# A change to a kernel

A Trainium2 kernel in raw Bass. Each change is traced through the code before it is run; then its result is given, and at the end why.

## The inputs

From the reference program:

~~~python
D_MODEL = 1024
BATCH = 1
SEQ = 512
DEPTH = 2
N_MIXERS = 4
D_FF = 2816
NORM_EPS = 1e-6
N_SUBLAYERS = 3
N_ADA = 3 * N_SUBLAYERS
POOL_WINDOWS = (2, 4, 8, 16)
POOL_GROUP = D_MODEL // len(POOL_WINDOWS)
POOL_MAX_W = max(POOL_WINDOWS)
FOX_HEADS = 16
FOX_HEAD_DIM = D_MODEL // FOX_HEADS
FOX_BLOCK = 128
S5_GROUP = 16
S5_GROUPS = D_MODEL // S5_GROUP
S5_STATE = 64
S5_DT_MIN = 1e-3
S5_DT_MAX = 1e-1
CONV_WIDTH = 3
LAYERS_PER_MIXER = tuple(len(range(m, DEPTH, N_MIXERS)) for m in range(N_MIXERS))
HEAD_DIM = 64
A_HEADS = 8
B_HEADS = 4
DILATED_CONFIGS = ((128, 1), (512, 4), (2048, 16))
MAX_WINDOW = 2048
Q_BLOCK = 128
A_WIDTH = A_HEADS * HEAD_DIM
B_QK_WIDTH = B_HEADS * 2 * HEAD_DIM
B_V_WIDTH = B_HEADS * 2 * HEAD_DIM
ATTN_IN = 3 * A_WIDTH + 2 * B_QK_WIDTH + B_V_WIDTH
ATTN_OUT = A_WIDTH + B_V_WIDTH
ATTN_SPLITS = (A_WIDTH, 2 * A_WIDTH, 3 * A_WIDTH, 3 * A_WIDTH + B_QK_WIDTH, 3 * A_WIDTH + 2 * B_QK_WIDTH)
LRU_WIDTH = D_MODEL
LRU_BLOCKS = 8
def setup_inputs(seed=0):
    out = dict(first_inputs(seed))
    for name, value in second_inputs(seed + 1).items():
        if name != "x":
            out[name + "_2"] = value
    return out
def setup_inputs(seed=0):
    import zlib
    import numpy as np
    out = dict(_drawn_inputs(seed))
    spreads = {}
    factors = {'norm_g': 3.893,
     'pool_scale': 3.228,
     'fox_q_gain': 8.0,
     'fox_k_gain': 8.0,
     'attn_norm_2': 3.626,
     'a_q_norm_2': 32.708,
     'a_k_norm_2': 40.372,
     'b_q_norm_2': 7.292,
     'b_k_norm_2': 7.352,
     'b_sub_norm_2': 157.857,
     'b_lam_q1_2': 32.448,
     'b_lam_k1_2': 200.0,
     'rec_norm_2': 20.439,
     'rec_conv_b_2': 13.783,
     'rec_gate_a_b_2': 58.646,
     'rec_gate_x_b_2': 57.278,
     'ffn_norm_2': 18.45,
     'ffn_conv_b_2': 31.924}
    for name, (base, spread) in spreads.items():
        noise = np.random.default_rng([zlib.crc32(name.encode()), seed]).standard_normal(out[name].shape)
        drawn = base * np.exp(spread * noise) if base else spread * noise
        out[name] = __import__('jax').numpy.asarray(drawn.astype(out[name].dtype))
    for name, factor in factors.items():
        out[name] = (out[name] * factor).astype(out[name].dtype)
    return out
~~~

## The kernel

This version passes the check below. Parts that the changes do not touch are left out, as marked.

~~~python
from contextlib import ExitStack
import numpy as np
import concourse.bass as bass
from concourse import mybir
F32, F32R, BF16, I32 = mybir.dt.float32, mybir.dt.float32r, mybir.dt.bfloat16, mybir.dt.int32
ALU = mybir.AluOpType
ACT = mybir.ActivationFunctionType
S, D, KT = 512, 1024, 8
DFF, FFN2 = 2816, 3072
NSUB = 6
ADA = 3 * D
EPS = 1e-6
RING = 4
HEADS, HD = 16, 64
MASKED = -1e30
RSQRT_SEED = float(0x5F3759DF)
# ... lines 17 to 30 stand in the diff
    NCOL += _w
# ... lines 32 to 50 stand in the diff
    seq.append(("finish", {}))
    at = dict(c=0, g=0, n=0, x=0, e=0, cv=0, q=0, a=0, o=0)
    plan = []
    for kind, f in seq:
        st = dict(f, kind=kind, **at)
        plan.append(st)
        add = dict(c=0, g=0, n=0, x=0, e=0, cv=0, q=0, a=0, o=0)
# ... lines 58 to 61 left out
        elif kind == "ffn":
            for ng, nt in f["halves"]:
                add["c"] += 4 * ng + nt
                add["g"] += ng + 2
                add["e"] += ng
                add["x"] += 6
# ... lines 68 to 74 stand in the diff
            add.update(g=1, a=HEADS, o=KT - 1)
        elif kind == "project":
            add.update(c=8, g=2, x=6)
        elif kind == "rec":
# ... lines 79 to 83 left out
    for st, after in zip(plan, plan[1:] + [None]):
# ... lines 85 to 88 left out
def build(nc, A, out, upto=None):
    plan, NCH = make_plan(upto)
    ctx = ExitStack()
    with ctx:
        def sb(name, shape, dt=F32, at=None):
            return (at or ctx).enter_context(nc.sbuf_tensor(name, shape, dt))
        def sem(name):
            return ctx.enter_context(nc.semaphore(name))
        raw = sb("raw", [128, RING, 1024])
        wh = sb("wh", [128, RING, 1024], F32R)
        wl = sb("wl", [128, RING, 1024], F32R)
        X = sb("X", [128, KT, S])
        HH = sb("HH", [128, KT, S], F32R)
        HL = sb("HL", [128, KT, S], F32R)
        with ExitStack() as hidden:
            AH = sb("AH", [128, 12, S], F32R, hidden)
            AL = sb("AL", [128, 12, S], F32R, hidden)
        arena = sb("arena", [128, 12 * 1024])
        acc = sb("acc", [128, 2, ADA])
        piece = sb("piece", [128, 2, PIECE])
        with ExitStack() as temps:
            WK = sb("WK", [128, 4, S], F32, temps)
# ... lines 111 to 117 stand in the diff
        par = sb("par", [128, NCOL])
        ident = sb("ident", [128, 128])
        identb = sb("identb", [128, 128], BF16)
        maskb = sb("maskb", [128, 128], BF16)
# ... lines 122 to 124 left out
        mod = sb("mod", [128, NSUB, 24])
# ... lines 126 to 128 left out
        lam = sb("lam", [128, 8])
# ... lines 130 to 133 left out
        QB = arena[:, 0:4096].rearrange("p (k t) -> p k t", k=KT)
        KB = arena[:, 4096:8192].rearrange("p (k t) -> p k t", k=KT)
        VB = arena[:, 8192:12288].rearrange("p (k c) -> p k c", k=4)
        XIN = QB.rearrange("p k t -> p (k t)").rearrange("p (a c) -> p a c", a=4)
# ... lines 138 to 154 stand in the diff
            o = (4096 if t < 4 else 10240) + 512 * (t % 4)
            return arena[:, o:o + 512]
        def lru_i(t):
# ... lines 158 to 166 left out
        PS = [ctx.enter_context(nc.psum_tensor(f"PS{i}", [128, 4, 512], F32)) for i in range(2)]
        def attend_bank(b, g):
            return PS[(g + b // 4) % 2][:, b % 4, :]
        negcum = nc.dram_tensor("negcum", (HEADS, S), F32, kind="Internal").ap()
        raw_full = [sem(f"raw_full{r}") for r in range(RING)]
        ada0_in = [sem(f"ada0_in{i}") for i in range(4)]
        piece_in = [sem(f"piece_in{i}") for i in range(2)]
# ... lines 174 to 181 stand in the diff
            "xt_done", "x_ready", "sq_ready", "sq_added", "sq_used", "mean_ready"))
        seed_ready, root_ready, rb_ready = (sem(n) for n in (
            "seed_ready", "root_ready", "rb_ready"))
        ht_done, hh_done, h_ready, vec_step, act_step = (sem(n) for n in (
            "ht_done", "hh_done", "h_ready", "vec_step", "act_step"))
        gate_act, act_hi, a_ready, conv_base, tap_done, prod = (sem(n) for n in (
            "gate_act", "act_hi", "a_ready", "conv_base", "tap_done", "prod"))
        qk_square, qk_stat, qk_var, qk_root, qk_done, v_half = (sem(n) for n in (
            "qk_square", "qk_stat", "qk_var", "qk_root", "qk_done", "v_half"))
        f_neg, f_exp, cum_done, cum_out = (sem(n) for n in (
            "f_neg", "f_exp", "cum_done", "cum_out"))
        score_done, s_ready, p_ready, tr_done, pt_act, pt_vec = (sem(n) for n in (
            "score_done", "s_ready", "p_ready", "tr_done", "pt_act", "pt_vec"))
        pv_done, pv_read, sub_normed, o_turned, o_hi, o_ready = (sem(n) for n in (
# ... lines 196 to 203 stand in the diff
            "gate_used", "gates_done", "tanh_done", "exp_done", "t_read", "root_done"))
        ix_done, y_done, gelu_ready, y_prod, y_hi = (sem(n) for n in (
            "ix_done", "y_done", "gelu_ready", "y_prod", "y_hi"))
        out_rows, out_vec, out_act, out_done = (sem(n) for n in (
            "out_rows", "out_vec", "out_act", "out_done"))
        def P(name, i=0, n=1):
            c = COL[name] + i
            return par[:, c:c + n]
        def attn_scales(fox):
            return [0, 0, 1, 1] if fox else [2, 3, 4, 5]
        def qk_dst(fox, i):
            if fox:
                return (QB if i < 2 else KB)[:, 4 * (i % 2):4 * (i % 2) + 4, :]
            return (QB if i % 2 == 0 else KB)[:, 4 * (i // 2):4 * (i // 2) + 4, :]
# ... lines 218 to 227 stand in the diff
            for k in range(KT):
                if k >= 4:
                    sp.wait_ge(ada0_step, k - 3)
                sp.dma_start(ADA0[:, k % 4, :], A["ada_w"][0, k * 128:(k + 1) * 128, 0:2 * D]).then_inc(ada0_in[k % 4], 16)
# ... lines 232 to 244 left out
            rows = out[0].rearrange("(a p) c -> p a c", p=128)
            sp.wait_ge(out_rows, 1)
            sp.dma_start(rows[:, :, 0:512], XOUT[:, :, 0:512]).then_inc(out_done, 16)
            for a in range(4):
                sp.wait_ge(out_vec if a % 2 else out_act, a // 2 + 1)
                sp.dma_start(rows[:, a, 512:D], XOUT[:, a, 512:D]).then_inc(out_done, 16)
            sp.wait_ge(out_done, 80)
        @block.gpsimd
        def _(pl):
            pl.memset(ones[:, :], 1.0).then_inc(const_done, 1)
# ... lines 255 to 261 stand in the diff
            def load_piece(m):
                if m >= 2:
                    pl.wait_ge(pool_step, 2 * (m - 1))
# ... lines 265 to 271 left out
            for m, (s, k, c, n) in enumerate(pieces):
# ... lines 273 to 275 left out
                pl.wait_ge(piece_in[m % 2], 16 * (m // 2 + 1))
                pl.tensor_tensor(w, w, cond[:, k:k + 1].broadcast_to((128, n)), ALU.mult).then_inc(pool_step, 1)
                pl.wait_ge(pool_step, 2 * m + 1)
                if k == 0:
                    pl.tensor_copy(a, w).then_inc(pool_step, 1)
                else:
                    pl.tensor_tensor(a, a, w, ALU.add).then_inc(pool_step, 1)
                if k == KT - 1 and c + n == ADA:
                    pl.wait_ge(pool_step, 2 * m + 2)
# ... lines 285 to 299 stand in the diff
                        pl.wait_ge(cum_done, 1)
                        pl.dma_start(negcum, HT[0:HEADS, 0, :]).then_inc(cum_out, 16)
                        pl.wait_ge(cum_out, 16)
                    for h in range(HEADS):
                        a = st["a"] + h
                        if h >= 2:
                            pl.wait_ge(s_ready, 4 * (a - 1))
                        elif h == 0:
                            pl.wait_ge(qk_done, 2 * (st["q"]))
# ... lines 309 to 325 left out
        def _(act):
            at = dict(split=0)
            F = nc.scalar.activation
# ... lines 329 to 334 left out
            def split_until(n):
                while at["split"] < min(n, NCH):
                    split(at["split"])
                    at["split"] += 1
# ... lines 339 to 349 left out
            def square(nm, k):
                n = nm["n"]
                if k % 4 < 3:
                    act.wait_ge(x_ready, nm["x"] - 6 + (k // 4) * 3 + k % 4 + 1)
                else:
                    act.wait_ge(bank_free, nm["g"] - 1 + k // 4)
                if 3 <= k <= 6:
                    act.wait_ge(sq_added, 6 * n + k - 2)
                slot = SUM_SLOT if k == 0 else LAST_SLOT if k == 7 else (k - 1) % 2
                F(WK[:, slot, :], X[:, k, :], ACT.Square).then_inc(sq_ready, 1)
            def tilewise_tail(st, c, nt):
                nm = st["next"]
                for t in range(4):
                    split_until(c + chunks_to(nt, t) + RING - 1)
                    if nm:
                        for k in (range(4) if t == 0 else ()):
                            square(nm, k)
                        square(nm, 4 + t)
                if not nm:
                    split_until(c + nt // 2 + RING)
# ... lines 370 to 377 left out
            def hidden_group(st, e, g, c_end, cv, j, dt, it):
# ... lines 379 to 392 left out
                if st["conv"] is None:
                    act.wait_ge(bank_free, g + 1 + it * 2)
                else:
                    act.wait_ge(prod, cv + 1 + it * 2)
                dst = AH[:, dt:dt + 2, :] if isinstance(dt, int) else AH[:, bass.ds(dt, 2), :]
                F(dst, PR[:, :, :], ACT.Copy).then_inc(act_hi, 1)
            for st in plan:
                kind, c, g = st["kind"], st["c"], st["g"]
                if kind == "norm":
                    n = st["n"]
                    act.wait_ge(mean_ready, n + 1)
# ... lines 404 to 426 stand in the diff
                    for ng, nt in st["halves"]:
                        pairs = ng // 2
# ... lines 429 to 441 left out
                        for half in range(2):
                            if half == 1 and c + nt // 2 == c_last:
                                tilewise_tail(st, c, nt)
                            else:
                                split_until(c + nt // 2 + RING)
# ... lines 447 to 454 stand in the diff
                elif kind == "attproj":
                    if st["fox"]:
                        split_until(c + 1 + RING)
                        act.wait_ge(f_neg, 1)
                        F(WK[0:HEADS, 1, :], WK[0:HEADS, 0, :], ACT.Exp).then_inc(f_exp, 1)
                        act.wait_ge(cum_done, 1)
                        c, g = c + 1, g + 1
                    for i in range(4):
# ... lines 463 to 465 left out
                        dst = qk_dst(st["fox"], i)
# ... lines 467 to 585 left out
        def _(dve):
            at = dict(split=0, step=0)
            TT, TS, STT = nc.vector.tensor_tensor, nc.vector.tensor_scalar, nc.vector.scalar_tensor_tensor
            def link(ins):
                at["step"] += 1
                ins.then_inc(vec_step, 1)
                dve.wait_ge(vec_step, at["step"])
# ... lines 593 to 596 left out
            def split_until(n):
                while at["split"] < min(n, NCH):
                    split(at["split"])
                    at["split"] += 1
# ... lines 601 to 625 left out
            link(nc.vector.tensor_tensor_reduce(WK[:, 0, 0:64], P("lam", 0, 64), P("lam", 64, 64), 1.0, 0.0,
                                                ALU.mult, ALU.add, lam[:, 0:1]))
            nc.vector.tensor_tensor_reduce(WK[:, 0, 64:128], P("lam", 128, 64), P("lam", 192, 64), 1.0, 0.0,
                                           ALU.mult, ALU.add, lam[:, 1:2]).then_inc(lam_dot, 1)
# ... lines 630 to 640 left out
            def add_out(st, g, c_end, first, gate):
                dve.wait_ge(chunk_used, c_end)
                for t in range(4):
                    k = first + t
                    x, p = X[:, k, :], PS[g % 2][:, t, :]
                    if gate is None:
                        ins = TT(x, p, x, ALU.add)
                    else:
                        ins = STT(x, p, gate[:, k:k + 1], x, ALU.mult, ALU.add)
                    ins.then_inc(x_ready if t < 3 else bank_free, 1)
# ... lines 651 to 658 left out
            def add_square(nm, k):
                dve.wait_ge(sq_ready, 8 * nm["n"] + k + 1)
                if k > 1:
                    dve.wait_ge(sq_added, 6 * nm["n"] + k - 1)
                TT(WK[:, SUM_SLOT, :], WK[:, SUM_SLOT, :], WK[:, (k - 1) % 2, :], ALU.add).then_inc(sq_added, 1)
            def modulation(nm, i, g=None):
                s, ps = nm["s"], PS[(nm["g"] if g is None else g) % 2]
                dve.wait_ge(ada_sum, 2 * s + 1 + i)
                if i == 0:
                    link(TT(mod[:, s, 0:16], ps[:, 1, 0:16], P("adab", 24 * s, 16), ALU.add))
                    link(STT(mod[:, s, 8:16], mod[:, s, 8:16], 1.0, P("ng", KT * s, KT), ALU.add, ALU.mult))
                else:
                    gate = mod[:, s, 16:24]
                    half = 1.0 if s % 3 == 1 else 0.5
                    link(TT(gate, ps[:, 1, 16:24], P("adab", 24 * s + 16, 8), ALU.add))
                    link(TS(gate, gate, half, half, ALU.mult, ALU.add))
                    if s == 1:
                        link(TT(gate, gate, P("pscale", 0, KT), ALU.mult))
                if g is not None:
                    dve.sem_inc(gate_read, 1)
            def tilewise_tail(st, c, g, nt, gate):
                nm = st["next"]
                for t in range(4):
                    split_until(c + chunks_to(nt, t) + RING - 1)
                    dve.wait_ge(chunk_used, c + chunks_to(nt, t))
                    k = 4 + t
                    x, p = X[:, k, :], PS[g % 2][:, t, :]
                    if gate is None:
                        ins = TT(x, p, x, ALU.add)
                    else:
                        ins = STT(x, p, gate[:, k:k + 1], x, ALU.mult, ALU.add)
                    ins.then_inc(x_ready if t < 3 else bank_free, 1)
                    if nm:
                        if t == 0:
                            for i in (1, 2, 3):
                                add_square(nm, i)
                        elif t == 1 and nm["s"] is not None:
                            modulation(nm, 0)
                        if t < 3:
                            add_square(nm, k)
                    if st is plan[-2] and t == 1:
                        dve.wait_ge(xt_done, KT + 1)
                        nc.vector.tensor_copy(XOUT[:, :, 0:512], PS[(g + 1) % 2][:, :, :]).then_inc(out_rows, 1)
                if not nm:
                    split_until(c + nt // 2 + RING)
            def head_scores(a, i, fox, g):
# ... lines 705 to 707 left out
                for bk, qts in ((0, (0, 2)), (1, (1,)), (2, (3,))):
                    dve.wait_ge(score_done, 3 * a + bk + 1)
                    for qt in qts:
                        w, o = 128 * (qt + 1), (128 if qt == 2 else 0)
                        bias = TB[:, a % 2, 0:w] if fox else TB[:, a % 2, SEG[qt]:SEG[qt + 1]]
# ... lines 713 to 715 left out
            def hidden_group(st, e, g, cv, j, dt, it):
# ... lines 717 to 720 left out
                else:
                    for tap in (1, 0):
                        sh = 2 - tap
# ... lines 724 to 736 left out
                dst, hi = ((AL[:, dt:dt + 2, :], AH[:, dt:dt + 2, :]) if isinstance(dt, int) else
                           (AL[:, bass.ds(dt, 2), :], AH[:, bass.ds(dt, 2), :]))
                TT(dst, PR[:, :, :], hi.bitcast(F32), ALU.subtract).then_inc(a_ready, 1)
            for st in plan:
# ... lines 741 to 749 left out
                elif kind == "norm":
                    n, s, ps = st["n"], st["s"], PS[g % 2]
                    dve.wait_ge(sq_used, n + 1)
                    TS(st4[:, 0, :], ps[:, 0, 0:4], 1.0 / D, EPS, ALU.mult, ALU.add).then_inc(mean_ready, 1)
# ... lines 754 to 757 left out
                    STT(y, t_, 1.5, y, ALU.add, ALU.mult).then_inc(root_ready, 1)
                    if s == 0:
                        for k in range(5, KT):
                            ada0(k)
                        split_until(2)
# ... lines 763 to 770 stand in the diff
                        hh = HH[:, k, :].bitcast(F32)
                        if s is not None:
                            STT(HL[:, k, :], HT[:, k % 2, :], mod[:, s, k:k + 1], hh, ALU.add, ALU.subtract)\
# ... lines 774 to 810 stand in the diff
                        STT(HT[:, k % 2, :], X[:, k, :], gain, ps[:, 2, :], ALU.mult, ALU.mult)\
                            .then_inc(ht_done if k < 7 else bank_free, 1)
                        if k >= 1:
                            finish_tile(k - 1)
                        if k == 2 and s:
# ... lines 816 to 823 stand in the diff
                    c_last = c + sum(4 * ng + nt for ng, nt in st["halves"])
                    for ng, nt in st["halves"]:
# ... lines 826 to 839 left out
                        for half in range(2):
                            if half == 1 and c + nt // 2 == c_last:
                                tilewise_tail(st, c, g, nt, gate)
                            else:
                                split_until(c + nt // 2 + RING)
                                if st["gate"] == 0 and early and half == 0:
                                    modulation(dict(s=0), 1, g + 1)
                                add_out(st, g, c + nt // 2, 4 * half, gate)
# ... lines 848 to 857 stand in the diff
                    add_out(st, g, c + 4, 0, gate)
                    tilewise_tail(st, c + 4, g + 1, 8, gate)
                elif kind == "attproj":
                    if st["fox"]:
                        split_until(c + 1 + RING)
                        dve.wait_ge(chunk_used, c + 1)
                        z, e_, w, m = (WK[0:HEADS, i, :] for i in (0, 1, 2, 3))
                        p, zz, mn = SG[0:HEADS, 0, :], SG[0:HEADS, 1, :], PR[0:HEADS, 0, :]
                        TS(mn, PS[g % 2][0:HEADS, 0, :], P("bf")[0:HEADS, :], None, ALU.add).then_inc(bank_free, 1)
                        dve.wait_ge(bank_free, g + 1)
# ... lines 868 to 876 left out
                    for i in range(4):
# ... lines 878 to 880 left out
                        dst = qk_dst(st["fox"], i)
                        gain = gains[:, attn_scales(st["fox"])[i]:attn_scales(st["fox"])[i] + 1]
# ... lines 883 to 906 left out
                elif kind == "attend":
                    a0, fox = st["a"], st["fox"]
                    for i in range(HEADS + 4):
# ... lines 910 to 924 left out
                        if 0 <= h < HEADS:
                            W = 128 if wide else 64
# ... lines 927 to 1036 left out
        def _(pe):
# ... lines 1038 to 1065 left out
            def group(c, g, n, tiles, ready=None, inserts=None, dc=0, dg=0, swap=False):
                if g >= 2:
                    pe.wait_ge(bank_free, dg + (g - 1))
                for k in range(n):
                    lo_after = None
                    for s_, v in (ready(k) if ready else ()):
                        if k == 0 and s_ is h_ready and not swap:
                            lo_after = (s_, v)
                            pe.wait_ge(hh_done, v)
                        else:
                            pe.wait_ge(s_, v)
                    unit(c + k // 2, k % 2, g, lambda j: tiles(k, j), k == 0, k == n - 1, dc, swap, lo_after)
                    if inserts and k in inserts:
                        inserts[k]()
            def ada_sums(nm, i0, i1, g=None):
                s = nm["s"]
                if s == 0 and i0 == 0:
                    pe.wait_ge(ada0_step, KT)
                else:
                    pe.wait_ge(ada_ready, s + 1)
                sums = PS[(nm["g"] if g is None else g) % 2][:, 1, :]
                for i in range(i0, i1):
                    mm = MM(sums[:, i:i + 1], acc[:, s % 2, 128 * i:128 * i + 128], ones[:, 0:1], start=True, stop=True)
                if i1 in (16, 24):
                    mm.then_inc(ada_sum, 1)
# ... lines 1091 to 1094 left out
            def square_sums(nm, slot):
                if slot == SUM_SLOT:
                    pe.wait_ge(sq_added, 6 * nm["n"] + 6)
                else:
                    pe.wait_ge(sq_ready, 8 * nm["n"] + 8)
                for a in range(4):
                    mm = MM(PS[nm["g"] % 2][:, 0, a:a + 1], WK[:, slot, 128 * a:128 * a + 128], ones[:, 0:1],
                            start=(slot == SUM_SLOT and a == 0), stop=(slot == LAST_SLOT), skip_group_check=True)
                if slot == LAST_SLOT:
                    mm.then_inc(sq_used, 1)
# ... lines 1105 to 1112 left out
            def tilewise(st, c, g, nt, operand, ready=None):
                nm = st["next"]
                pe.wait_ge(bank_free, g - 1)
                for b in range(4 * nt):
                    j, k, r = b // nt, b % nt, (c + b // 8) % RING
                    if b % 8 == 0:
                        pe.wait_ge(lo_done, c + b // 8 + 1)
                    if nm and b == (2 * nt if nt > 2 else 4 * nt - 1):
                        pe.wait_ge(bank_free, nm["g"] - 1)
                        if nm["s"] is not None:
                            ada_sums(nm, 0, 16)
                    if st is plan[-2] and b == 2 * nt:
                        turn_back(g + 1, 0)
                    if nm and nt > 2 and b == 4 * nt - 2:
                        square_sums(nm, SUM_SLOT)
                    if ready and k == 0:
                        pe.wait_ge(*ready(j))
                    xh, xl = operand(j, k)
                    w = slice(128 * (b % 8), 128 * (b % 8) + 128)
                    for i, (l, x) in enumerate(((wh[:, r, w], xh), (wh[:, r, w], xl), (wl[:, r, w], xh))):
                        mm = MM(PS[g % 2][:, j, :], l, x, start=(k == 0 and i == 0), stop=(k == nt - 1 and i == 2))
                    if b % 8 == 7:
                        mm.then_inc(chunk_used, 1)
                if nm and nt == 2:
                    square_sums(nm, SUM_SLOT)
# ... lines 1138 to 1167 left out
            for st in plan:
                kind, c, g, n = st["kind"], st["c"], st["g"], st["n"]
                h_ready_at = lambda k: [(h_ready, 8 * n - 8 + k + 1)]
                if kind == "start":
                    pe.wait_ge(x_in, 16)
                    for k in range(KT):
                        for a in range(4):
                            mm = nc.tensor.transpose(PS[k // 4][:, k % 4, 128 * a:128 * a + 128],
                                                     XIN[:, a, 128 * k:128 * k + 128], ident[:, :])
                        mm.then_inc(xt_done, 1)
                elif kind == "norm":
                    ps, s = PS[g % 2], st["s"]
# ... lines 1180 to 1191 left out
                    for a in range(4):
                        mm = MM(ps[:, 2, 128 * a:128 * a + 128], st4[:, 1, a:a + 1].broadcast_to((128, 128)), ident[:, :],
# ... lines 1194 to 1198 left out
                elif kind == "ffn":
                    e = st["e"]
                    c_last = c + sum(4 * ng + nt for ng, nt in st["halves"])
                    for ng, nt in st["halves"]:
# ... lines 1203 to 1212 left out
                        for half in range(2):
                            if st["gate"] == 0 and early and half == 1:
                                pe.wait_ge(bank_free, g - 1)
                                ada_sums(dict(s=0), 16, 24, g)
                                pe.wait_ge(gate_read, 1)
                            if half == 1 and c + nt // 2 == c_last:
                                tilewise(st, c, g, nt, lambda j, k: (AH[:, k, :], AL[:, k, :]))
                            else:
                                group(c, g, nt, a_tile, (lambda k: [(a_ready, e + k // 2 + 2)]))
# ... lines 1222 to 1232 stand in the diff
                        def go():
                            pe.wait_ge(qk_square, idx + 1)
                            MM(PS[gq % 2][:, t, :], bones[:, :], WK[:, t, :], start=True, stop=True).then_inc(qk_stat, 1)
                        return go
                    if st["fox"]:
                        pe.wait_ge(bank_free, g - 1)
                        for k in range(KT):
                            pe.wait_ge(h_ready, 8 * n - 8 + k + 1)
                            if k == 0:
                                pe.wait_ge(lo_done, c + 1)
                            w = slice(128 * k, 128 * k + 128)
                            r = c % RING
                            for i, (l, x) in enumerate(((wh[:, r, w], HH[:, k, :]), (wh[:, r, w], HL[:, k, :]),
                                                        (wl[:, r, w], HH[:, k, :]))):
                                mm = MM(PS[g % 2][:, 0, :], l, x, start=(k == 0 and i == 0), stop=(k == KT - 1 and i == 2))
# ... lines 1248 to 1266 left out
                elif kind == "attend":
                    a0, fox = st["a"], st["fox"]
                    pe.wait_ge(bank_free, g)
                    blocks = [(qt, kt) for qt in QORDER for kt in range(qt + 1)]
                    for i in range(HEADS + 2):
# ... lines 1272 to 1275 left out
                        if 2 <= i <= HEADS + 1:
                            b, h = a - 2, i - 2
                            wide = not fox and h >= 8
                            W = 128 if wide else 64
# ... lines 1280 to 1284 left out
                            for m, (qt, kt) in enumerate(blocks):
                                mm = MM(attend_bank(7, g)[:, W * qt:W * qt + W], PTS[:, m, :], VB[:, kt, col:col + W],
# ... lines 1287 to 1333 left out
def _pack(inp):
    f = {k: np.asarray(v) for k, v in inp.items()}
    units = []
    def rows(w, k):
        return w[128 * k:128 * k + 128]
# ... lines 1339 to 1342 left out
    def tilewise(w, c):
        nk = w.shape[0] // 128
        blocks = [rows(w, k)[:, c + 128 * j:c + 128 * j + 128] for j in range(4) for k in range(nk)]
        for i in range(0, len(blocks), 4):
            units.append(np.concatenate(blocks[i:i + 4], 1))
    def project(w):
        dense(w, (0,))
        tilewise(w, 512)
    def ffn(w_in, w_out, halves):
        width, g0, k0 = w_in.shape[1] // 2, 0, 0
        for ng, nt in halves:
# ... lines 1354 to 1358 left out
            part = w_out[128 * k0:128 * (k0 + nt)]
# ... lines 1360 to 1362 left out
            else:
                dense(part, (512,))
            g0, k0 = g0 + ng, k0 + nt
    h1, h2 = [(6, 12), (5, 10)], [(6, 12), (6, 12)]
# ... lines 1367 to 1375 stand in the diff
    forget[:, :, :HEADS] = fx[:, 3 * D:].reshape(KT, 128, HEADS).transpose(1, 0, 2)
    units += [forget.reshape(128, 1024)[:, :512], forget.reshape(128, 1024)[:, 512:]]
    dense(fx, range(0, 3 * D, 512))
    project(f["fox_w_o"][0])
# ... lines 1380 to 1386 left out
    for half in range(2):
# ... lines 1388 to 1390 left out
    project(f["rec_w_out_2"][0])
    ffn(f["ffn_w_up_2"][1], f["ffn_w_down_2"][1], h2)
    n = len(units) // 2
# ... lines 1394 to 1400 stand in the diff
    def cols(v):
        return np.asarray(v).reshape(-1, 128).T
# ... lines 1403 to 1409 left out
    for n_, k_ in (("fq", "fox_q_gain"), ("fk", "fox_k_gain"), ("aq", "a_q_norm_2"), ("ak", "a_k_norm_2"),
                   ("bq", "b_q_norm_2"), ("bk", "b_k_norm_2")):
# ... lines 1412 to 1421 left out
    gb = np.stack([f["rec_gate_a_b_2"][0], f["rec_gate_x_b_2"][0]]).reshape(2, KT, 128)
    put("gbias", gb.transpose(2, 1, 0).reshape(128, KT * 2))
# ... lines 1424 to 1431 stand in the diff
    mask = np.where(np.arange(128)[:, None] >= np.arange(128)[None], 0, MASKED).astype(np.float32)
    bones = np.kron(np.eye(2), np.ones((64, 64))).astype(np.float32)
    dist = np.arange(S)[:, None] - np.arange(S)[None]
    causal = dist >= 0
    count = (causal & (dist <= 128)) * 1 + (causal & (dist % 4 == 0)) + (causal & (dist % 16 == 0))
# ... lines 1437 to 1444 left out
def kernel(**inputs):
    import concourse.bacc as _bacc
    from concourse.bass_utils import run_bass_kernel_spmd as _run
    stream, params = _pack(inputs)
# ... lines 1449 to 1452 left out
    A = {n: nc.dram_tensor("in_" + n, a.shape, mybir.dt.from_np(a.dtype), kind="ExternalInput").ap()
# ... lines 1454 to 1458 left out
~~~

## The check

Each version is built for the chip and then run in the instruction-level simulator with its race detector on. The run must end, and the outputs must be finite and agree with the reference within bounds. A version can fail by a data race, a semaphore race, a deadlock, NaN or inf, wrong values, a read of memory that it has not written, or a refusal by the build. The simulator fills memory that was never written with NaN and refuses most reads of bytes that still belong to an earlier tile.

## Change 1, to the kernel above

~~~diff
--- before.py
+++ after.py
@@ -17,14 +17,15 @@
 SEG = [0, 128, 384, 768, 1280]
 QORDER = (0, 2, 1, 3)
 SUM_SLOT, LAST_SLOT = 3, 2
-POOL_ORDER = (4, 5, 6, 7, 0, 1, 2, 3)
+BAND = 144
+NBAND = 4 * 2 * BAND
 PIECE = 768
 NPIECE = ADA // PIECE
 LOG1P = [1 / 3, 1 / 5, 1 / 7, 1 / 9, 1 / 11, 1 / 13, 1 / 15]
 _COLS = [("c", KT), ("adab", NSUB * 24), ("ng", NSUB * KT), ("pscale", KT), ("attn_norm", KT), ("rec_norm", KT),
          ("ffn_norm", 2 * KT), ("fq", 1), ("fk", 1), ("aq", 1), ("ak", 1), ("bq", 1), ("bk", 1), ("bsub", 1),
          ("bf", 1), ("ffnconv", 2 * 12 * 4 * 4), ("recconv", KT * 5), ("gbias", KT * 2), ("aparam", KT),
-         ("lam", 256), ("invc", 64)]
+         ("lam", 256)]
 COL, NCOL = {}, 0
 for _n, _w in _COLS:
     COL[_n] = NCOL
@@ -32,19 +33,19 @@
 def make_plan(upto=None):
     seq = [("start", {})]
     for s in range(NSUB):
-        seq.append(("norm", dict(s=s, pool=(s == 1))))
+        seq.append(("norm", dict(s=s)))
         if s == 1:
             seq.append(("poolmix", dict(s=s)))
         elif s == 4:
             seq += [("attproj", dict(fox=True)), ("attend", dict(fox=True)), ("project", dict(gate=s, src="attend"))]
         else:
             seq.append(("ffn", dict(gate=s, conv=None, halves=[(6, 12), (5, 10)])))
-    seq += [("norm", dict(s=None, gain="attn_norm", gcol=0, pool=False)), ("attproj", dict(fox=False)),
+    seq += [("norm", dict(s=None, gain="attn_norm", gcol=0)), ("attproj", dict(fox=False)),
             ("attend", dict(fox=False)), ("project", dict(gate=None, src="attend")),
-            ("norm", dict(s=None, gain="ffn_norm", gcol=0, pool=False)),
+            ("norm", dict(s=None, gain="ffn_norm", gcol=0)),
             ("ffn", dict(gate=None, conv=0, halves=[(6, 12), (6, 12)])),
-            ("norm", dict(s=None, gain="rec_norm", gcol=0, pool=False)), ("rec", {}), ("project", dict(gate=None, src="rec")),
-            ("norm", dict(s=None, gain="ffn_norm", gcol=KT, pool=False)),
+            ("norm", dict(s=None, gain="rec_norm", gcol=0)), ("rec", {}), ("project", dict(gate=None, src="rec")),
+            ("norm", dict(s=None, gain="ffn_norm", gcol=KT)),
             ("ffn", dict(gate=None, conv=1, halves=[(6, 12), (6, 12)]))]
     if upto is not None:
         seq = seq[:upto]
@@ -68,7 +69,7 @@
                 if f["conv"] is not None:
                     add["cv"] += ng
         elif kind == "poolmix":
-            add.update(c=2, g=2, x=6)
+            add.update(c=2, g=4, x=6)
         elif kind == "attproj":
             add.update(c=24 + f["fox"], g=6 + f["fox"], q=4)
         elif kind == "attend":
@@ -111,7 +112,7 @@
             SG = sb("SG", [128, 2, S], F32, temps)
             PR = sb("PR", [128, 2, S], F32, temps)
             HT = sb("HT", [128, 2, S], F32, temps)
-            sb("spare", [128, 1280], F32, temps)
+            bands = sb("bands", [128, 1280], F32, temps)
         SP_ = sb("SP_", [128, 2, 1280])
         PTS = sb("PTS", [128, 10, 128])
         TB = sb("TB", [128, 2, 1280])
@@ -138,17 +139,7 @@
         ADA0 = arena[:, 4096:12288].rearrange("p (a c) -> p a c", a=4)
         OT = acc[:, 0, 0:1024].rearrange("p (s q w) -> p s q w", s=2, q=4)
         OTMP = acc[:, 0, 1024:1536].rearrange("p (q w) -> p q w", q=4)
-        LPAD = S + 16
-        PADS = arena[:, 0:8 * LPAD].rearrange("p (k t) -> p k t", k=KT)
-        SUMS = [arena[:, (8 + 2 * i) * LPAD:(10 + 2 * i) * LPAD].rearrange("p (k t) -> p k t", k=2) for i in range(5)]
-        def window_sums(engine_add, pair, bufs):
-            src, lo, sh, i = PADS[:, 2 * pair:2 * pair + 2, :], 0, 1, 0
-            while sh < 2 << pair:
-                dst = SUMS[bufs[i % len(bufs)]]
-                lo += sh
-                engine_add(dst[:, :, lo:LPAD], src[:, :, lo:LPAD], src[:, :, lo - sh:LPAD - sh])
-                src, sh, i = dst, sh * 2, i + 1
-            return src
+        ZT = arena[:, 0:4096].rearrange("p (a c) -> p a c", a=4)
         acc_tiles = acc[:, :, :].rearrange("p a c -> p (a c)").rearrange("p (k t) -> p k t", k=12)
         spare_tiles = piece[:, :, :].rearrange("p a c -> p (a c)").rearrange("p (k t) -> p k t", k=3)
         def lru_r(t):
@@ -174,8 +165,8 @@
         bias_in = [sem(f"bias_in{i}") for i in range(2)]
         hi_done, lo_done, chunk_used, bank_free = (sem(n) for n in (
             "hi_done", "lo_done", "chunk_used", "bank_free"))
-        par_in, x_in, const_done = (sem(n) for n in (
-            "par_in", "x_in", "const_done"))
+        par_in, x_in, bands_in, const_done = (sem(n) for n in (
+            "par_in", "x_in", "bands_in", "const_done"))
         cond_done, ada0_step, ada_ready, ada_sum, gate_read, pool_step = (sem(n) for n in (
             "cond_done", "ada0_step", "ada_ready", "ada_sum", "gate_read", "pool_step"))
         xt_done, x_ready, sq_ready, sq_added, sq_used, mean_ready = (sem(n) for n in (
@@ -196,8 +187,7 @@
             "pv_done", "pv_read", "sub_normed", "o_turned", "o_hi", "o_ready"))
         lam_dot, lam_exp, sp_neg, sp_exp = (sem(n) for n in (
             "lam_dot", "lam_exp", "sp_neg", "sp_exp"))
-        pad_done, pool_out, tree_step, tree_done = (sem(n) for n in (
-            "pad_done", "pool_out", "tree_step", "tree_done"))
+        mixed, mixed_all, pooled = (sem(n) for n in ("mixed", "mixed_all", "pooled"))
         rc_base, rc_tap, rc_conv, rc_hi, rc_ready = (sem(n) for n in (
             "rc_base", "rc_tap", "rc_conv", "rc_hi", "rc_ready"))
         gate_used, gates_done, tanh_done, exp_done, t_read, root_done = (sem(n) for n in (
@@ -218,10 +208,11 @@
         block = ctx.enter_context(nc.Block())
         @block.sync
         def _(sp):
-            sp.dma_start(par[:, :], A["params"]).then_inc(par_in, 16)
+            sp.dma_start(par[:, :], A["params"][:, 0:NCOL]).then_inc(par_in, 16)
             sp.dma_start(ident[:, :], A["ident"]).then_inc(par_in, 16)
             sp.dma_start(maskf[:, :], A["mask"]).then_inc(par_in, 16)
             sp.dma_start(bones[:, :], A["bones"]).then_inc(par_in, 16)
+            sp.dma_start(bands[:, 0:NBAND], A["params"][:, NCOL:NCOL + NBAND]).then_inc(bands_in, 16)
             sp.dma_start(XIN, A["x"].rearrange("b (a p) c -> p (b a) c", p=128)).then_inc(x_in, 16)
             def load(c, slot):
                 sp.dma_start(raw[:, slot, :], A["stream"][c, :, :]).then_inc(raw_full[slot], 16)
@@ -255,7 +246,6 @@
             pl.wait_ge(par_in, 64)
             pl.wait_ge(cond_done, 1)
             pl.wait_ge(ada0_step, 5)
-            at = dict(tree=0)
             nsub = sum(1 for st in plan if st["kind"] == "norm" and st["s"] is not None)
             pieces = [(0, k, 2 * D + q * 512, 512) for k in range(KT) for q in range(2)]
             pieces += [(s, k, q * PIECE, PIECE) for s in range(1, nsub) for k in range(KT) for q in range(NPIECE)]
@@ -285,15 +275,6 @@
                     pl.sem_inc(ada_ready, 1)
                 if m + 2 < len(pieces):
                     load_piece(m + 2)
-                if s == 2 and k == KT - 1 and c + n == ADA:
-                    def add(dst, a, b):
-                        pl.tensor_tensor(dst, a, b, ALU.add).then_inc(tree_step, 1)
-                        at["tree"] += 1
-                        pl.wait_ge(tree_step, at["tree"])
-                    for i, (pair, bufs) in enumerate(((2, (2, 4)), (3, (4, 3)))):
-                        pl.wait_ge(pad_done, 2 * i + 2)
-                        window_sums(add, pair, bufs)
-                        pl.sem_inc(tree_done, 1)
             for st in plan:
                 if st["kind"] == "attend":
                     if st["fox"]:
@@ -404,23 +385,16 @@
                     F(st4[:, 1, :], st4[:, 0, :], ACT.Abs_reciprocal_sqrt).then_inc(seed_ready, 1)
                     split_until(c + RING)
                     for i in range(KT):
-                        k = POOL_ORDER[i] if st["pool"] else i
+                        k = i
                         if i < 7:
                             act.wait_ge(ht_done, 7 * n + i + 1)
                         else:
                             act.wait_ge(bank_free, g + 1)
-                        if st["pool"]:
-                            pad = PADS[:, k, 16:LPAD]
-                            F(pad, pad, ACT.Identity, bias=mod[:, st["s"], k:k + 1]).then_inc(pad_done, 1)
-                        elif st["s"] is not None:
+                        if st["s"] is not None:
                             F(HH[:, k, :], HT[:, k % 2, :], ACT.Identity,
                               bias=mod[:, st["s"], k:k + 1]).then_inc(hh_done, 1)
                         else:
                             F(HH[:, k, :], HT[:, k % 2, :], ACT.Copy).then_inc(hh_done, 1)
-                    for pair in range(4) if st["pool"] else ():
-                        act.wait_ge(pool_out, pair + 1)
-                        F(HH[:, 2 * pair:2 * pair + 2, :], PADS[:, 2 * pair:2 * pair + 2, 16:LPAD], ACT.Copy)\
-                            .then_inc(hh_done, 2)
                 elif kind == "ffn":
                     e, cv, j = st["e"], st["cv"], 0
                     c_last = c + sum(4 * ng + nt for ng, nt in st["halves"])
@@ -447,8 +421,12 @@
                             c += nt // 2
                             g += 1
                 elif kind == "poolmix":
-                    split_until(c + 1 + RING)
-                    tilewise_tail(st, c + 1, 2)
+                    for part in range(2):
+                        act.wait_ge(chunk_used, c + part + 1)
+                        F(ZT[:, 0:2, 512 * part:512 * part + 512], PS[(g + part) % 2][:, 0:2, :], ACT.Copy).then_inc(mixed, 1)
+                        split_until(c + part + 1 + RING)
+                    for k in range(KT):
+                        square(st["next"], k)
                 elif kind == "project":
                     split_until(c + 4 + RING)
                     tilewise_tail(st, c + 4, 8)
@@ -763,8 +741,6 @@
                         modulation(st, 0)
                     if s != 0:
                         split_until(st["c"] + RING)
-                    if st["pool"]:
-                        link(nc.vector.memset(PADS[:, :, 0:16], 0.0))
                     dve.wait_ge(rb_ready, n + 1)
                     def finish_tile(k):
                         dve.wait_ge(hh_done, 8 * n + k + 1)
@@ -774,37 +750,7 @@
                                 .then_inc(h_ready, 1)
                         else:
                             TT(HL[:, k, :], HT[:, k % 2, :], hh, ALU.subtract).then_inc(h_ready, 1)
-                    def pool_lo(pair):
-                        dve.wait_ge(hh_done, 8 * n + 2 * pair + 2)
-                        tiles = slice(2 * pair, 2 * pair + 2)
-                        TT(HL[:, tiles, :], PADS[:, tiles, 16:LPAD], HH[:, tiles, :].bitcast(F32), ALU.subtract)\
-                            .then_inc(h_ready, 2)
-                    if st["pool"]:
-                        for i, k in enumerate(POOL_ORDER):
-                            if i == 4:
-                                modulation(st, 1)
-                            STT(PADS[:, k, 16:LPAD], X[:, k, :], mod[:, s, 8 + k:9 + k], ps[:, 2, :], ALU.mult, ALU.mult)\
-                                .then_inc(ht_done if i < 7 else bank_free, 1)
-                        for pair in range(4):
-                            w = 2 << pair
-                            if pair < 2:
-                                dve.wait_ge(pad_done, 6 + 2 * pair)
-                                sums = window_sums(lambda dst, a, b: link(TT(dst, a, b, ALU.add)), pair,
-                                                   ((0,), (1, 0))[pair])
-                            else:
-                                dve.wait_ge(tree_done, pair - 1)
-                                sums = SUMS[pair]
-                            pads = PADS[:, 2 * pair:2 * pair + 2, :]
-                            count = P("invc", 16 * pair, w).unsqueeze(1).broadcast_to((128, 2, w))
-                            head, first, rest = sums[:, :, 16:16 + w], pads[:, :, 16:16 + w], slice(16 + w, LPAD)
-                            link(TT(head, head, count, ALU.mult))
-                            link(TT(first, head, first, ALU.subtract))
-                            STT(pads[:, :, rest], sums[:, :, rest], 1.0 / w, pads[:, :, rest], ALU.mult, ALU.subtract)\
-                                .then_inc(pool_out, 1)
-                            if pair:
-                                pool_lo(pair - 1)
-                        pool_lo(3)
-                    for k in range(KT) if not st["pool"] else ():
+                    for k in range(KT):
                         gain = mod[:, s, 8 + k:9 + k] if s is not None else P(st["gain"], st["gcol"] + k)
                         if k >= 2:
                             dve.wait_ge(h_ready, 8 * n + k - 1)
@@ -816,8 +762,7 @@
                             modulation(st, 1)
                         if s == 0 and k in (2, 4):
                             split_until(2 + k // 2)
-                    if not st["pool"]:
-                        finish_tile(KT - 1)
+                    finish_tile(KT - 1)
                 elif kind == "ffn":
                     e, cv, j = st["e"], st["cv"], 0
                     gate = None if st["gate"] is None else mod[:, st["gate"], 16:24]
@@ -848,10 +793,24 @@
                             c += nt // 2
                             g += 1
                 elif kind == "poolmix":
-                    gate = mod[:, st["s"], 16:24]
-                    split_until(c + 1 + RING)
-                    add_out(st, g, c + 1, 0, gate)
-                    tilewise_tail(st, c + 1, g + 1, 2, gate)
+                    gate, nm = mod[:, st["s"], 16:24], st["next"]
+                    for part in range(2):
+                        dve.wait_ge(chunk_used, c + part + 1)
+                        nc.vector.tensor_copy(ZT[:, 2:4, 512 * part:512 * part + 512], PS[(g + part) % 2][:, 2:4, :])\
+                            .then_inc(mixed, 1)
+                        dve.wait_ge(mixed, 2 * part + 2)
+                        dve.sem_inc(mixed_all, 1)
+                        dve.sem_inc(bank_free, 1)
+                        split_until(c + part + 1 + RING)
+                    for k in range(KT):
+                        dve.wait_ge(pooled, k + 1)
+                        x = X[:, k, :]
+                        STT(x, PS[(g + 2 + k // 4) % 2][:, k % 4, :], gate[:, k:k + 1], x, ALU.mult, ALU.add)\
+                            .then_inc(x_ready if k % 4 < 3 else bank_free, 1)
+                        if k == 5:
+                            modulation(nm, 0)
+                        if 1 <= k < KT - 1:
+                            add_square(nm, k)
                 elif kind == "project":
                     gate = None if st["gate"] is None else mod[:, st["gate"], 16:24]
                     split_until(c + 4 + RING)
@@ -1222,11 +1181,35 @@
                             c, g = c + nt // 2, g + 1
                         e = e2
                 elif kind == "poolmix":
-                    group(c, g, 2, lambda k, j: (HH[:, 2 * (j // 2) + k, :], HL[:, 2 * (j // 2) + k, :]),
-                          lambda k: [(h_ready, 8 * n - 8 + 3 + k)])
-                    tilewise(st, c + 1, g + 1, 2,
-                             lambda j, k: (HH[:, 4 + 2 * (j // 2) + k, :], HL[:, 4 + 2 * (j // 2) + k, :]),
-                             lambda j: (h_ready, 8 * n - 2 + 2 * (j // 2)))
+                    nm = st["next"]
+                    for part in range(2):
+                        pe.wait_ge(bank_free, g + part - 1)
+                        pe.wait_ge(lo_done, c + part + 1)
+                        r, ps = (c + part) % RING, PS[(g + part) % 2]
+                        for kk in range(4):
+                            k, w = 4 * part + kk, slice(256 * kk, 256 * kk + 256)
+                            pe.wait_ge(h_ready, 8 * n - 8 + k + 1)
+                            for a in range(4):
+                                o, t = ps[:, a, 256 * (kk // 2):256 * (kk // 2) + 256], slice(128 * a, 128 * a + 128)
+                                for i, (l, x) in enumerate(((HH[:, k, t], wh[:, r, w]), (HH[:, k, t], wl[:, r, w]),
+                                                            (HL[:, k, t], wh[:, r, w]))):
+                                    mm = MM(o, l, x, start=(kk == 0 and i == 0), stop=(kk == 3 and i == 2),
+                                            skip_group_check=True)
+                        mm.then_inc(chunk_used, 1)
+                    pe.wait_ge(bands_in, 16)
+                    for d in range(KT):
+                        half, j = d // 4, d % 4
+                        if j == 0:
+                            pe.wait_ge(mixed_all, half + 1)
+                        if d == 7:
+                            pe.wait_ge(bank_free, nm["g"] - 1)
+                            ada_sums(nm, 0, 16)
+                        for b in range(4):
+                            n_, o = (BAND if b < 3 else 128), (d // 2 * 2 + (b > 0)) * BAND
+                            mm = MM(PS[(g + 2 + half) % 2][:, j, 128 * b:128 * b + n_], ZT[:, b, 128 * d:128 * d + 128],
+                                    bands[:, o:o + n_], start=(b == 0), stop=(b == 3), skip_group_check=True)
+                        mm.then_inc(pooled, 1)
+                    square_sums(nm, SUM_SLOT)
                 elif kind == "attproj":
                     q, pend = st["q"], []
                     def stat(gq, t, idx):
@@ -1367,9 +1350,8 @@
     wi, wo, fx = f["ffn_w_in"], f["ffn_w_out"], f["fox_w_in"][0]
     ffn(wi[0, 0], wo[0, 0], h1)
     pw = f["pool_w"][0]
-    for k in range(2):
-        units.append(np.concatenate([rows(pw[0], k), rows(pw[1], k)], 1))
-    tilewise(np.concatenate([pw[2], pw[3]], 1), 0)
+    for w in pw:
+        units.append(np.concatenate([rows(w, 0), rows(w, 1)], 1))
     ffn(wi[0, 1], wo[0, 1], h1)
     ffn(wi[1, 0], wo[1, 0], h1)
     forget = np.zeros((128, KT, 128), np.float32)
@@ -1394,7 +1376,7 @@
     stream = np.empty((n, 128, 1024), np.float32)
     for i, u in enumerate(units):
         stream[i // 2, :, 512 * (i % 2):512 * (i % 2) + 512] = u
-    par = np.zeros((128, NCOL), np.float32)
+    par = np.zeros((128, NCOL + NBAND), np.float32)
     def put(name, a):
         a = np.asarray(a)
         par[:a.shape[0], COL[name]:COL[name] + a.shape[1]] = a
@@ -1424,8 +1406,13 @@
     put("aparam", cols(f["rec_a_param_2"]))
     lam = np.concatenate([f[k][0] for k in ("b_lam_q1_2", "b_lam_k1_2", "b_lam_q2_2", "b_lam_k2_2")])
     put("lam", np.broadcast_to(lam, (128, 256)))
+    at, to = np.arange(128)[:, None], np.arange(BAND)[None]
     for i, wd in enumerate((2, 4, 8, 16)):
-        par[:, COL["invc"] + 16 * i:COL["invc"] + 16 * i + 16] = 1.0 / np.minimum(np.arange(16) + 1, wd)
+        seen = (to >= at) & (to - at < wd)
+        for later in range(2):
+            band = seen / (wd if later else np.minimum(to + 1, wd)) - (to == at)
+            o = NCOL + (2 * i + later) * BAND
+            par[:, o:o + BAND] = band
     return stream, par
 def _tables():
     ident = np.eye(128, dtype=np.float32)
~~~

### Trace

1. Hunks in diff order.
 - Constants: `POOL_ORDER` goes, `BAND = 144` and `NBAND = 1152` come, and column `invc` leaves `par`.
 - Plan: the `pool` flag goes and poolmix takes `g=4` in place of 2.
 - SBUF: `spare` becomes `bands` [128,1280]. `PADS`/`SUMS` go and `ZT = arena[:, 0:4096]` comes.
 - Semaphores: `bands_in`, `mixed`, `mixed_all`, `pooled` replace the four pool and tree ones.
 - sync: `par` is read from a column range, and one DMA fills `bands`.
 - gpsimd: the window tree goes.
 - ACT: the norm loses its pool branch. Poolmix copies PSUM banks 0:2 to `ZT`, then squares.
 - DVE: the norm loses pooling. Poolmix copies banks 2:4 to `ZT`, increments `mixed_all` and `bank_free`, then adds into `X`.
 - PE: token-major mixing goes into two groups, band matmuls into two more.
 - Host: weights are packed as plain rows, and bands are appended to params.

2. Space and overlays. The temps after `WK` (2048 words) are `SG`, `PR`, `HT` (1024 each) and `bands` (1280). That totals 6400 words, equal to `SP_` 2560 + `PTS` 1280 + `TB` 2560. `bands` therefore sits at 5120..6399, exactly `TB[:, 1, :]`. Could an early bias load overwrite it? The printed bias loop has `elif h == 0: pl.wait_ge(qk_done, ...)` ahead of h=1 on the same queue, and qk_done belongs to attproj, long after poolmix. The bias DMA lines are left out. Growth is zero, because `spare` already held these bytes. 1152 columns fit in 1280.

3. Host layout. Each unit is `[rows(w,0), rows(w,1)]`, 512 columns, so chunk c holds w0 and w1 in four 256-column slices. PE reads slice `256*kk` with k = 4*part+kk: kk=0,1 are the halves of group 2*part, and kk=2,3 those of the next. There are four units, as before, so `c=2` stands.

4. Mathematics. Pooling acts on tokens and mixing on channels within one window group, so the two commute. The band has `seen / width - (to == at)`; for window 16, to-at reaches 15, so to reaches 142 < 144. Block b=0 uses the divisor min(to+1, wd), later blocks wd. The index `(d // 2 * 2 + (b > 0)) * BAND` matches `(2 * i + later) * BAND`. For b=2 the output is 256..399, and for b=3 384..511, inside the bank.

5. Written bits. In mixing, kk=0,i=0 starts bank a and clears its 2 KiB; kk=2 then finds columns 256:512 clear and overwrites. In bands, b=0 starts on 0:144; b=1 writes 128:272, adding on 128:144 and overwriting elsewhere. The Trainium skill's PSUM page states this clear over the whole bank and the per-column add or overwrite. Both sums come out right.

6. Bank accounting. Groups g..g+3 need four `bank_free` increments: two `dve.sem_inc(bank_free, 1)` and the STTs at k=3 and k=7. `nm["g"]` is g+4, so `square` at k=3 waits for g+3 and at k=7 for g+4, which both match. x_ready gets six. PE part 0 waits g-1. Part 1 waits g, which the norm's k=7 STT supplies; it reuses PS[(g-1)%2], the norm's own.

7. Part 0 across engines. ACT: wait chunk_used c+1, copy banks 0:2, `.then_inc(mixed, 1)`, split up to chunk c+RING, wait chunk_used c+2, copy, `.then_inc(mixed, 1)`. DVE: wait chunk_used c+1, `tensor_copy(...).then_inc(mixed, 1)`, then `dve.wait_ge(mixed, 2 * part + 2)`, here 2. Is the value 2 reached only by ACT part 0 plus DVE part 0?

8. What holds back ACT part 1? It needs chunk_used c+2, from PE part 1. PE part 1 waits bank_free g (norm), lo_done c+2 and h_ready up to 8n. The norm's `split_until(st["c"] + RING)` on DVE had already covered chunk c_norm+RING-1, past c+1 because the norm takes no chunk. None of these waits needs DVE's part-0 copy. ACT's split of chunk c+RING sits between its copies; its body is left out, but overwriting `wh` needs chunk_used c+1, and the low half for that chunk is DVE's later work. No printed line ties ACT part 1 to DVE part 0.

9. Hence ACT0 + ACT1 can bring `mixed` to 2 while DVE's copy of part 0 is still running. DVE's wait runs on the sequencer after the copy is dispatched; issue is not completion, so its queue position does not help. `mixed_all` and `bank_free` would then rise early, and PE d=0 could read `ZT[:, 2:4, ...]` unwritten, or overwrite PS[g%2] banks 2:4 still being read. In the usual timing DVE0 arrives first, yet the ACT1 increment remains unordered with DVE's wait for 2. The part-1 wait for 4 is sound, being the total of all increments.

10. Remaining order. `ZT` covers AH tiles 0-7, whose last readers are earlier on PE than chunk_used c+1. Band matmuls wait for `bands_in` 16, a single DMA's full count. At d=7 PE waits bank_free g+3, given by STT k=3, before `ada_sums` writes bank 1 of PS[g%2]. DVE's `modulation(nm, 0)` at k=5 waits on those sums, and PE needs no later DVE work for them: no cycle. `add_square` 1..6 follows the STT of the same k, so sq_added reaches 6n+6 for `square_sums`.

11. PSUM sharing. ACT reads banks 0,1 and DVE banks 2,3 of one tensor while PE writes the other tensor; no collision while the waits hold. The gpsimd removals leave no printed wait on `tree_done`, `pad_done` or `pool_out`.

12. Weighing. Layout, arithmetic, counts and space close. The one open fault is `mixed`, incremented by two engines and waited on at the intermediate value 2, which two different pairs of increments can meet. The data race on `ZT` is only its consequence on an unlucky schedule, while the unordered increment against the wait exists on every schedule. The forecast is a semaphore race at DVE's part-0 wait.

Verdict before the run: it fails with a semaphore race (chance of passing: 13 in 100).

### Result

The version failed with a semaphore race.

~~~text
SemaphoreRace: Activation (I-1688) increments semaphore 172:mixed from 3 to 4 and is not ordered after DVE (I-5096)'s wait for it >= 2, which can be met by DVE (I-5094) (incremented it to 2) and also by this update: on hardware the wait may pass after either.
~~~

## Trying a fix

Step 9 found it: Activation's part-1 copy is the update of `mixed` from 3 to 4, DVE's own part-0 copy incremented it to 2, and `dve.wait_ge(mixed, 2 * part + 2)` is the wait. Each engine's copies need their own count.

~~~diff
--- before.py
+++ after.py
@@ -188,5 +188,6 @@
         lam_dot, lam_exp, sp_neg, sp_exp = (sem(n) for n in (
             "lam_dot", "lam_exp", "sp_neg", "sp_exp"))
-        mixed, mixed_all, pooled = (sem(n) for n in ("mixed", "mixed_all", "pooled"))
+        mixed_act, mixed_vec, mixed_all, pooled = (sem(n) for n in (
+            "mixed_act", "mixed_vec", "mixed_all", "pooled"))
         rc_base, rc_tap, rc_conv, rc_hi, rc_ready = (sem(n) for n in (
             "rc_base", "rc_tap", "rc_conv", "rc_hi", "rc_ready"))
@@ -424,5 +425,6 @@
                     for part in range(2):
                         act.wait_ge(chunk_used, c + part + 1)
-                        F(ZT[:, 0:2, 512 * part:512 * part + 512], PS[(g + part) % 2][:, 0:2, :], ACT.Copy).then_inc(mixed, 1)
+                        F(ZT[:, 0:2, 512 * part:512 * part + 512], PS[(g + part) % 2][:, 0:2, :], ACT.Copy)\
+                            .then_inc(mixed_act, 1)
                         split_until(c + part + 1 + RING)
                     for k in range(KT):
@@ -798,6 +800,7 @@
                         dve.wait_ge(chunk_used, c + part + 1)
                         nc.vector.tensor_copy(ZT[:, 2:4, 512 * part:512 * part + 512], PS[(g + part) % 2][:, 2:4, :])\
-                            .then_inc(mixed, 1)
-                        dve.wait_ge(mixed, 2 * part + 2)
+                            .then_inc(mixed_vec, 1)
+                        dve.wait_ge(mixed_vec, part + 1)
+                        dve.wait_ge(mixed_act, part + 1)
                         dve.sem_inc(mixed_all, 1)
                         dve.sem_inc(bank_free, 1)
~~~

Each semaphore now has one writer, whose part-1 increment follows its part-0 increment, so neither wait for 1 can be met by the wrong copy. `mixed_all` and `bank_free` then rise only after all four banks are copied; their counts stay. No cycle arises, since neither copy waits for the other. The cost is one more semaphore, likely within the 256 on the core, of which some are reserved. The remaining risk is a second fault in the new band or overlay code that the first one hid. Chance of passing: 86 in 100.

The patched version passed the check.

The pass confirms that splitting `mixed` by engine cures the race; the patched version was not run on a chip. It costs one semaphore and asks for no order beyond what the waits for 2 and 4 were meant to give. The forecast's "neither copy waits for the other" holds only within a part: DVE's part-1 copy stands behind the wait for ACT's part-0 copy. There is still no cycle, since no printed wait of ACT's copies needs a DVE copy. The build accepted the added semaphore.

## Why change 1 failed

A wait must not be meetable by an increment ordered neither after it nor after the increments it counted. The message gives the hazard. The Trainium skill's vector page adds that the next op's start gap is no data-visibility fence. By the code, if DVE's part-0 copy is late enough on a chip, PE could read `ZT[:, 2:4]` too early; this was not run. Before the change, `pad_done`, `pool_out` and `tree_done` had one writer each in the printed lines.

The trace in hindsight. The forecast before the first run was right, and steps 7 to 9 decided it. One detail of step 9 is wrong: PE at d=0 writes only bank 0 of `PS[g%2]` (`j = d % 4`), and banks 2 and 3 are overwritten at d=2 and d=3; the verdict does not rest on it. Step 8 rested partly on left-out lines, the `split` bodies and the norm's plan entry; the result settles that they supply no order. Step 2 left the bias DMA lines unread. The patched version keeps the same layout, bands, bank counts and overlay, so its pass supports steps 2 to 6, 10 and 11 in the simulator only.

To carry over. When a change has two engines increment one semaphore, each by 1, over several rounds, check for each intermediate wait whether one engine's next-round increment can stand in for the other's missing one; only the wait for the full total is then safe by count alone. An intermediate wait is safe too when every increment that it does not count is ordered after the wait or after the increments that it counts, which one semaphore per engine gives here.
